# A change to a kernel

A Trainium2 kernel in raw Bass. Each change is traced through the code before it is run; then its result is given, and at the end why.

## The inputs

From the reference program:

~~~python
D_MODEL = 1024
BATCH = 1
SEQ = 512
DEPTH = 2
GRID_W = 64
CTX_LEN = 256
N_MIXERS = 2
N_CONV_LAYERS = (DEPTH + 1) // 2
N_ATTN_LAYERS = DEPTH // 2
CONV_WIDTH = 31
HEAD_DIM = 64
N_HEADS = D_MODEL // HEAD_DIM
N_KV_HEADS = N_HEADS // 4
GQA_GROUP = N_HEADS // N_KV_HEADS
QKV_DIM = (N_HEADS + 2 * N_KV_HEADS) * HEAD_DIM
WINDOW = 128
BLOCK = 128
ROPE_BASE = 10000.0
D_FF = 2816
FFN_CONV_WIDTH = 3
EPS = 1e-6
NEG = -1e30
DEPTH_2 = 1
MEM_LEN = 256
RMS_EPS = 1e-6
F_GROUPS = 8
F_GROUP_DIM = 64
F_WIDTH = F_GROUPS * F_GROUP_DIM
MLA_HEADS = 8
QK_NOPE_DIM = 64
QK_ROPE_DIM = 32
V_HEAD_DIM = 64
Q_LORA_RANK = 384
KV_LORA_RANK = 256
ROPE_THETA = 10000.0
Q_BLOCK = 128
MLA_OUT = MLA_HEADS * V_HEAD_DIM
MIX_WIDTH = F_WIDTH + MLA_OUT
IN_WIDTH = F_WIDTH + Q_LORA_RANK + KV_LORA_RANK + QK_ROPE_DIM
IN_SPLITS = (F_WIDTH, F_WIDTH + Q_LORA_RANK, F_WIDTH + Q_LORA_RANK + KV_LORA_RANK)
MEM_HEADS = 4
MEM_HEAD_DIM = D_MODEL // MEM_HEADS
N_EXPERTS = 16
CAPACITY_FACTOR = 2
def setup_inputs(seed=0):
    out = dict(first_inputs(seed))
    for name, value in second_inputs(seed + 1).items():
        if name != "x":
            out[name + "_2"] = value
    return out
def setup_inputs(seed=0):
    import zlib
    import numpy as np
    out = dict(_drawn_inputs(seed))
    spreads = {}
    factors = {'norm1_g': 3.033,
     'conv_b_pw1': 7.6,
     'conv_b_dw': 4.733,
     'conv_ln_g': 2.764,
     'conv_ln_b': 7.015,
     'conv_b_pw2': 5.133,
     'attn_sink': 64.0,
     'ffn_b_dw': 3.63,
     'g_mix_2': 4.56,
     'g_q_lat_2': 8.0,
     'g_kv_lat_2': 8.0,
     'g_mem_q_2': 8.0,
     'g_mem_kv_2': 8.0,
     'g_ffn_2': 4.058,
     'g_final_2': 8.017}
    for name, (base, spread) in spreads.items():
        noise = np.random.default_rng([zlib.crc32(name.encode()), seed]).standard_normal(out[name].shape)
        drawn = base * np.exp(spread * noise) if base else spread * noise
        out[name] = jnp.asarray(drawn.astype(out[name].dtype))
    for name, factor in factors.items():
        out[name] = (out[name] * factor).astype(out[name].dtype)
    return out
~~~

## The kernel

This version passes the check below. Parts that the changes do not touch are left out, as marked.

~~~python
import collections
import math
from contextlib import contextmanager
import numpy as np
import concourse.bass as bass
from concourse import mybir
F32 = mybir.dt.float32
F32R = mybir.dt.float32r
I32 = mybir.dt.int32
ACT = mybir.ActivationFunctionType
ALU = mybir.AluOpType
AX = mybir.AxisListType
P = 128
D = 1024
KD = D // P
HALF_K = KD // 2
LAT, CTX = 512, 256
TOK = LAT + CTX
# ... lines 19 to 56 left out
class Steps:
# ... lines 58 to 65 left out
    def wait(self):
        self.eng.wait_ge(self.sem, self.base + self.n)
class Program:
    def __init__(self, nc, dram):
        self.nc, self.dram = nc, dram
# ... lines 71 to 80 left out
        self.gap_landed = nc_sem("ada_gap_landed")
        self.expert_landed = [nc_sem(f"expert_landed{i}") for i in range(N_SLOTS)]
        first = self.expert_landed[-1].num + 1
# ... lines 84 to 87 left out
        self.small_end = base + 8192
        at = self.small_end
# ... lines 90 to 99 left out
        self.arena = at
        self.tmp = at + 2 * HID * TOK * 4
# ... lines 102 to 108 left out
        self.G1B = self.keep("G1B", [P, KD, 2], F32)
        self.SC = self.keep("SC", [P, KD, 32], F32)
        self.GAINS = self.keep("GAINS", [P, KD, 1], F32)
# ... lines 112 to 118 stand in the diff
        return self.nc.alloc_sbuf_tensor_at(name, shape, dtype, offset=offset)
    def keep(self, name, shape, dtype):
        t = self.at(name, shape, dtype, self.small)
        self.small += (4 * math.prod(shape[1:]) + 31) // 32 * 32
        assert self.small <= self.small_end, (name, self.small - self.small_end)
# ... lines 124 to 149 left out
        self.prog, self.at_, self.end = prog, (start + 31) // 32 * 32, end
# ... lines 151 to 157 left out
def run_units(eng, n, step):
    rounds = max((n - 4) // 4, 0)
    if rounds > 1:
        with eng.Fori(0, rounds) as i:
            for s in range(4):
                step(i, s)
    elif rounds == 1:
        for s in range(4):
            step(0, s)
    for u in range(4 * rounds, n):
        step(u // 4, u % 4)
def ahead(g, i, s, by):
    if isinstance(i, int) and 4 * i + s + by >= g.n:
        if g.next is None:
# ... lines 172 to 174 left out
def load_ahead(prog, sp, g, i, s):
    to, u = ahead(g, i, s, RAWS)
    if to is None:
# ... lines 178 to 182 left out
    to, _ = ahead(g, i, s, SPLITS)
    if to is None:
        return
    at = g.base + s + SPLITS
# ... lines 187 to 191 left out
    to, _ = ahead(g, i, s, SPLITS)
    if to is None:
        return
    at = g.base + s + SPLITS
# ... lines 196 to 212 left out
def multiply(prog, pe, g, i, s, xh, xl, segments, psum_free, before=0, ready=None):
    slot = (g.base + s) % SPLITS
    pe.wait_ge(prog.weights_lo, g.base + 4 * i + s + 1)
    pe.wait_ge(psum_free, before + 4 * i + s + 1)
# ... lines 217 to 228 left out
def multiply_all(prog, pe, g, xh, xl, segments, psum_free, ready, wait=lambda i, s: None, before=0):
    def step(i, s):
        wait(i, s)
        multiply(prog, pe, g, i, s, xh, xl, segments(4 * i + s), psum_free, before)
    if ready is None:
        run_units(pe, g.n, step)
        return
    multiply_first(prog, pe, g, xh, xl, segments, psum_free, ready, wait, before)
    rounds = max((g.n - 4) // 4, 0)
    for s in range(2, 4):
        step(0, s)
    if rounds > 1:
        with pe.Fori(1, rounds) as i:
            for s in range(4):
                step(i, s)
    for u in range(4 * max(rounds, 1), g.n):
        step(u // 4, u % 4)
def multiply_behind(prog, pe, g, xh, xl, segments, psum_free, ready, before):
    multiply(prog, pe, g, 0, 0, xh, xl, segments, psum_free, before, ready)
    for s in range(1, 4):
        multiply(prog, pe, g, 0, s, xh, xl, segments, psum_free, before)
    for u in range(4, g.n):
        multiply(prog, pe, g, u // 4, u % 4, xh, xl, segments, psum_free, before)
def multiply_first(prog, pe, g, xh, xl, segments, psum_free, ready, wait=lambda i, s: None, before=0):
    for s in range(2):
        pe.wait_ge(prog.weights_lo, g.base + s + 1)
        wait(0, s)
        pe.wait_ge(psum_free, before + s + 1)
    for k in range(g.k):
        ready(k)
        for s in range(2):
            slot = (g.base + s) % SPLITS
            wh, wl = (w[:, slot, k * P:(k + 1) * P] for w in (prog.WHI, prog.WLO))
            for n, (w, x) in enumerate(((wh, xh), (wh, xl), (wl, xh))):
                for a, b, at in products(segments(s)):
                    last = pe.matmul(prog.PS[:, (before + s) % 4, at:at + b - a], w, x[:, k, a:b], start=(k == 0 and n == 0),
# ... lines 265 to 267 left out
def load_first_slices(prog, sp):
    prog.first_ring = prog.at("ADAW_0", [P, ADA_RING, 4 * 512], F32, prog.arena + 45536)
    for n in range(2):
        sp.dma_start(prog.X[:, 4 * n:4 * n + 4, :], prog.dram["xT"][:, 4 * n:4 * n + 4, :]).then_inc(prog.x_landed[n], 16)
    for n in range(ADA_RING):
        sp.dma_start(prog.first_ring[:, n, :], prog.dram["ada"][n]).then_inc(prog.ada_first[n], 16)
def start(prog):
    loaded, consts, silu = prog.sem("loaded"), prog.sem("consts"), prog.sem("silu")
    with prog.block("start") as block:
        @block.sync
        def _(sp):
            sp.dma_start(prog.PRM[:], prog.dram["params"]).then_inc(loaded, 16)
            sp.dma_start(prog.IDENT[:], prog.dram["ident"]).then_inc(loaded, 16)
            sp.dma_start(prog.DELTA[:], prog.dram["delta"]).then_inc(loaded, 16)
# ... lines 282 to 288 left out
        def _(dve):
            dve.memset(prog.ONES[:], 1.0 / D).then_inc(consts, 1)
            dve.memset(prog.EPSC[:], EPS).then_inc(consts, 1)
# ... lines 292 to 298 stand in the diff
    return [tile[:, s, :] for s in range(ADA_RING)]
class Ada:
    def __init__(self, prog, first, end, ring, rows, products=None, turned_at=None, sem=None, landed=None, begun=0):
        self.prog, self.first, self.rounds, self.begun = prog, first, end - first, begun
        self.slots, self.rows = ring, rows
        self.n_slots = len(ring)
        self.products = [prog.PS[:, 0, 0:512]] * self.rounds if products is None else products
        self.turned_at = prog.PS[:, 2, 0:192] if turned_at is None else turned_at
        self.src = prog.dram["ada"]
        sem = sem or prog.sem
        self.landed = [sem(f"ada_landed{s}") for s in range(self.n_slots)] if landed is None else landed
        self.used, self.kept, self.turned = sem("ada_used"), sem("ada_kept"), sem("ada_turned")
        self.step = sem("ada_step")
    def load(self, sp, n):
        slot = (n - self.begun) % self.n_slots
        sp.dma_start(self.slots[slot], self.src[KD * self.first + n]).then_inc(self.landed[slot], 16)
    def load_first(self, sp):
        for n in range(self.begun, self.begun + self.n_slots):
            self.load(sp, n)
    def load_rest(self, sp):
        for n in range(self.n_slots, KD * self.rounds):
            sp.wait_ge(self.used, n - self.n_slots + 1)
            self.load(sp, n)
    def multiply_round(self, pe, i):
        if i >= 1:
            pe.wait_ge(self.kept, i)
        for k in range(KD):
            self.multiply_slice(pe, KD * i + k)
        self.turn_round(pe, i)
    def multiply_slice(self, pe, n):
        k, m = n % KD, n - self.begun
        pe.wait_ge(self.landed[m % self.n_slots], 16 * (m // self.n_slots + 1))
        for j in range(4):
            last = pe.matmul(self.products[n // KD][32 * j:32 * j + 32, :], self.prog.SC[:, k, :],
                             self.slots[m % self.n_slots][:, j * 512:(j + 1) * 512], start=(k == 0), stop=(k == KD - 1))
        last.then_inc(self.used, 1)
    def turn_round(self, pe, i):
        pe.wait_ge(self.kept, i + 1)
        at = 32 * (self.first + i)
        turned = self.turned_at[:, at:at + 32].rearrange("p (j c t) -> p c j t", j=4, c=4)
        for c in range(4):
            last = pe.matmul(turned[:, c, :, :], self.rows[:, c * P:(c + 1) * P], self.prog.prm("pick", 0, 8),
                             start=True, stop=True)
        last.then_inc(self.turned, 1)
    def keep_round(self, act, i):
        act.wait_ge(self.used, KD * (i + 1) - self.begun)
        if i >= 1:
            act.wait_ge(self.turned, i)
        act.activation(self.rows[:], self.products[i], ACT.Copy).then_inc(self.kept, 1)
    def finish(self, dve, parts, gains):
        prog = self.prog
        step = Steps(dve, self.step)
        dve.wait_ge(self.turned, self.rounds)
        for l, a, b in parts:
            bias = PARAMS[f"ada_b{l}"][0]
            step.did(dve.tensor_tensor(prog.MOD[l][:, 8 * a:8 * b, :].rearrange("p a b -> p (a b)"),
                                       self.turned_at[:, 96 * l + 16 * a:96 * l + 16 * b],
                                       prog.PRM[:, bias + 16 * a:bias + 16 * b], ALU.add))
        step.wait()
        for l, n in gains:
            step.did(dve.scalar_tensor_tensor(prog.GAIN[l][n][:], prog.MOD[l][:, 24 * n + 8:24 * n + 16, :], 1.0,
                                              prog.prm3(f"norm{n + 1}_{l}", 2), ALU.add, ALU.mult))
        if (0, 2, 6) in parts:
# ... lines 362 to 373 stand in the diff
        n = (b - a) // 4
        for j in range(4):
            yield slice(32 * j, 32 * j + 32), slice(at, at + n), slice(512 * t, 512 * t + n), a + j * n, a + (j + 1) * n
        at += n
def narrow_parts(segments):
    at = 0
# ... lines 380 to 383 left out
def sum_blocks(prog, pe, sums, x, segments, start, stop):
    for rows, _, cols, a, b in blocks(segments):
        last = pe.matmul(sums[rows, cols], prog.ONES[:, 0:32], x(a, b), start=start, stop=stop)
    return last
def spread_blocks(prog, pe, wide, narrow, segments):
    for rows, cols, _, a, b in blocks(segments):
        pick = prog.IDENT[:, rows.start:rows.start + 1].to_broadcast([P, P])
        last = pe.matmul(wide[:, a:b], pick, narrow[:, cols], start=True, stop=True)
    return last
def chunks_of(pe, norm):
    return norm and (lambda k: pe.wait_ge(norm.lo, k + 1))
class Norm:
    def __init__(self, prog, gain, shift, segments, reg=None):
        self.prog, self.gain, self.shift, self.segments = prog, gain, shift, segments
        self.tok = tok = segments[-1][1]
        self.out_hi, self.out_lo = prog.XNH, prog.XNL
        reg = reg or prog.region(prog.tmp, prog.top)
# ... lines 401 to 409 left out
        self.hi, self.lo = prog.sem("hi"), prog.sem("lo")
# ... lines 411 to 423 left out
    def chunks_on_scalar(self, act):
        for k in range(KD):
            act.wait_ge(self.normed, k + 1)
            if k >= 2:
                act.wait_ge(self.lo, k - 1)
            for t, (a, b) in enumerate(self.segments):
                ins = act.activation(self.scaled[:, k % 2, a:b], self.sq[:, k % 2, a:b], ACT.Identity,
                                     bias=0.0 if self.shift is None else self.shift[:, k, t:t + 1], scale=self.gain[:, k, t:t + 1])
# ... lines 432 to 434 left out
    def on_tensor(self, pe):
        self.sums_on_tensor(pe)
        self.spread_on_tensor(pe)
    def sums_on_tensor(self, pe):
        for k in range(KD):
            pe.wait_ge(self.squared, k + 1)
            sum_blocks(self.prog, pe, self.mean, lambda a, b: self.sq[:, k % 2, a:b], self.segments,
                       k == 0, k == KD - 1).then_inc(self.summed, 1)
    def spread_on_tensor(self, pe):
        pe.wait_ge(self.inverted, 1)
        spread_blocks(self.prog, pe, self.rstd, self.root_of, self.segments).then_inc(self.rstd_done, 1)
# ... lines 446 to 448 left out
    def on_vector(self, dve, behind_first=None):
        self.factor_on_vector(dve)
        dve.wait_ge(self.rstd_done, 1)
        for k in range(KD + 1):
# ... lines 453 to 458 left out
            if k >= 1:
                dve.wait_ge(self.hi, k)
                dve.tensor_tensor(self.out_lo[:, k - 1, 0:self.tok], self.scaled[:, (k - 1) % 2, :],
                                  f32(self.out_hi[:, k - 1, 0:self.tok]), ALU.subtract).then_inc(self.lo, 1)
class Squares:
    def __init__(self, prog, squares, total):
        self.prog, self.sq, self.total = prog, squares, total
        prog.squares = total
# ... lines 467 to 485 left out
class PreparedNorm(Norm):
# ... lines 487 to 496 left out
    def sums_on_tensor(self, pe):
        for j in range(self.count):
            last = pe.matmul(self.mean[:, j:j + 1], self.total[:, j * P:(j + 1) * P], self.prog.ONES[:, 0:1], start=True, stop=True)
        last.then_inc(self.summed, 1)
    def spread_on_tensor(self, pe):
        pe.wait_ge(self.diagonal, 1)
        for a, b in self.segments:
            last = pe.matmul(self.rstd[:, a:b], self.prog.ONES[:], self.diag[:, a:b], start=True, stop=True)
        last.then_inc(self.rstd_done, 1)
# ... lines 506 to 512 left out
def conv_tap(prog, dve, steps, chunk, tap, others=0):
# ... lines 514 to 521 left out
def gated_convolution(prog, g, before):
    with prog.block("pw1") as block:
        before = before(prog.region(prog.arena, prog.arena + 26624))
# ... lines 525 to 527 left out
        prog.convolved = lambda k: C[:, k, :] if k < DVE_CHUNKS else V[:, k, 0:CLEN]
        sig = reg.take("SIG", [P, 2, TOK])
        rows = prog.at("ADAR_2", [P, 512], F32, prog.small_end + 24576)
# ... lines 531 to 536 left out
        psum_free, sigmoid, gated, padded = prog.sem("psum_free"), prog.sem("sigmoid"), prog.sem("gated"), prog.sem("pad")
# ... lines 538 to 541 left out
        ring = prog.at("ADAW_2", [P, LATER_RING, 4 * 512], F32, prog.small_end + 2 * 24576)
        ada = Ada(prog, 1, 3, [ring[:, n, :] for n in range(LATER_RING)], rows)
        late_ring = prog.late_ring = [prog.at(f"ADAL{n}", [P, 4 * 512], F32, prog.arena + at)[:]
                                      for n, at in enumerate((71392, 39392, 47584))]
        PS = prog.PS
        first = Ada(prog, 0, 1, ring_of(prog.first_ring), prog.at("ADAR_0", [P, 512], F32, prog.arena + 79584),
                    sem=lambda n: prog.sem("first_" + n), landed=prog.ada_first)
# ... lines 549 to 551 left out
        def _(sp):
# ... lines 553 to 562 left out
            def step(i, s):
# ... lines 564 to 575 left out
            for n, slot in enumerate(late_ring):
                sp.dma_start(slot, prog.dram["ada"][3 * KD + n]).then_inc(prog.ada_landed[n], 16)
        @block.scalar
        def _(act):
            before.statistics_on_scalar(act, lambda k: act.wait_ge(prog.x_landed[k // 4], 16))
# ... lines 581 to 584 left out
            act.wait_ge(first.step, 2)
            before.chunks_on_scalar(act)
            prog.use_table_of(act, ACT.Sigmoid)
            def step(i, s):
# ... lines 589 to 622 left out
        def _(dve):
# ... lines 624 to 631 left out
            dve.wait_ge(before.lo, KD)
            for a, b in ((0, LAT_AT), (LAT_AT + LAT, CTX_AT), (CTX_AT + CTX, VROOM)):
                dve.memset(V[:, :, a:b], 0.0).then_inc(padded, 1)
            def step(i, s):
# ... lines 636 to 659 left out
            rounds = g.n // 4 - 1
# ... lines 661 to 669 left out
            ada.finish(dve, [(0, 2, 6)], [(0, 1)]).wait()
        @block.tensor
        def _(pe):
            def wait(i, s):
                if s % 2 == 0:
                    pe.wait_ge(gated, 2 * i + s // 2 + 1)
# ... lines 676 to 683 left out
            multiply_all(prog, pe, g, prog.XNH, prog.XNL, lambda u: BOTH, psum_free, chunks_of(pe, before), wait)
# ... lines 685 to 714 left out
class LayerNormSilu:
    def __init__(self, prog):
        self.prog = prog
        reg = prog.region(prog.arena + 58464, prog.arena + 71392)
        self.tmp = reg.take("TMP", [P, 2, TOK])
# ... lines 720 to 722 left out
        rows = reg.take("ADAR", [P, 512])
        self.ada = Ada(prog, 3, 4, prog.late_ring, rows, [prog.PS[:, 2, 0:512]], prog.PS[:, 0, 0:192], landed=prog.ada_landed)
# ... lines 725 to 732 left out
        self.hi, self.lo = prog.sem("hi"), prog.sem("lo")
    def on_scalar(self, act):
# ... lines 735 to 738 left out
        for k in range(KD):
# ... lines 740 to 742 left out
            for a, b, at in self.spans:
                ins = act.activation(self.tmp[:, k % 2, a:b], self.prog.convolved(k)[:, at:at + b - a], ACT.Square)
# ... lines 745 to 749 left out
        for k in range(KD):
            act.wait_ge(self.normed, k + 1)
            if k >= 2:
                act.wait_ge(self.lo, k - 1)
            act.activation(self.full[:, k % 2, :], self.tmp[:, k % 2, :], ACT.Silu, bias=self.prog.prm("ln_b", k),
# ... lines 755 to 757 left out
    def on_tensor(self, pe):
        for k in range(KD):
            chunk = lambda a, b: self.prog.convolved(k)[:, a:b] if a < LAT else self.prog.convolved(k)[:, CCTX + a - LAT:CCTX + b - LAT]
            last = sum_blocks(self.prog, pe, self.mean_sum, chunk, BOTH, k == 0, k == KD - 1)
        last.then_inc(self.summed, 1)
        pe.wait_ge(self.mean_kept, 1)
        spread_blocks(self.prog, pe, self.mean, self.narrow[:, 0, :], BOTH).then_inc(self.mean_done, 1)
        for k in range(KD):
            pe.wait_ge(self.squared, k + 1)
            sum_blocks(self.prog, pe, self.var, lambda a, b: self.tmp[:, k % 2, a:b], BOTH,
                       k == 0, k == KD - 1).then_inc(self.sq_summed, 1)
        for n in range(2):
            self.ada.multiply_slice(pe, n)
        pe.wait_ge(self.inverted, 1)
        spread_blocks(self.prog, pe, self.rstd, self.narrow[:, 1, :], BOTH).then_inc(self.rstd_done, 1)
        for n in range(2, 4):
            self.ada.multiply_slice(pe, n)
    def on_vector(self, dve):
# ... lines 776 to 783 left out
        for k in range(KD + 1):
            if k < KD:
                if k >= 2:
                    dve.wait_ge(self.act_full, k - 1)
                for a, b, at in self.spans:
                    ins = dve.tensor_tensor(self.tmp[:, k % 2, a:b], self.prog.convolved(k)[:, at:at + b - a], self.rstd[:, a:b], ALU.mult)
                ins.then_inc(self.normed, 1)
            if k >= 1:
                dve.wait_ge(self.hi, k)
                dve.tensor_tensor(self.prog.XNL[:, k - 1, :], self.full[:, (k - 1) % 2, :], f32(self.prog.XNH[:, k - 1, :]),
                                  ALU.subtract).then_inc(self.lo, 1)
def convolution_output(prog, g, gate, bias):
    with prog.block(g.name) as block:
        norm = LayerNormSilu(prog)
        ada = norm.ada
        psum_free, scaled = prog.sem("psum_free"), prog.sem("scaled")
        tmp = norm.tmp
        squares = squares_in_arena(prog, TOK)
        @block.sync
        def _(sp):
            for n in range(3, KD):
                sp.wait_ge(ada.used, n - 2)
# ... lines 806 to 811 stand in the diff
            for u in range(g.n):
                if u >= 1:
                    squares.on_scalar(act, u - 1, psum_free, 4 + u)
# ... lines 815 to 818 left out
                for t, a, b, at in pieces(BOTH):
                    ins = act.activation(tmp[:, u % 2, a:b], prog.PS[:, u % 4, at:at + b - a], ACT.Identity, bias=bias(u, t), scale=gate(u, t))
                ins.then_inc(scaled, 1)
                if u == 0:
                    ada.keep_round(act, 0)
            split_hi_ahead(prog, act, g, (g.n - 1) // 4, (g.n - 1) % 4)
            squares.on_scalar(act, g.n - 1, psum_free, 4 + g.n)
        @block.vector
        def _(dve):
            norm.on_vector(dve)
            for u in range(g.n):
                if u < g.n - 1:
                    split_lo_ahead(prog, dve, g, u // 4, u % 4)
                else:
                    squares.on_vector(dve, u - 1)
                    step = ada.finish(dve, [(1, 0, 2)], [(1, 0)])
                dve.wait_ge(scaled, u + 1)
                dve.tensor_tensor(prog.X[:, u, :], tmp[:, u % 2, :], prog.X[:, u, :], ALU.add).then_inc(psum_free, 1)
                if u < g.n - 1:
                    squares.on_vector(dve, u - 1)
                else:
                    split_lo_ahead(prog, dve, g, u // 4, u % 4)
            squares.on_vector(dve, g.n - 1)
            step.wait()
        @block.tensor
        def _(pe):
            norm.on_tensor(pe)
            pe.nop().then_inc(psum_free, 4)
            def ready(k):
                pe.wait_ge(norm.lo, k + 1)
                if k in (3, 6):
                    ada.multiply_slice(pe, 3 + k // 3)
            multiply_first(prog, pe, g, prog.XNH, prog.XNL, lambda u: BOTH, psum_free, ready)
            for n in range(6, KD):
                ada.multiply_slice(pe, n)
            pe.wait_ge(ada.kept, 1)
            for u in range(2, g.n):
                multiply(prog, pe, g, u // 4, u % 4, prog.XNH, prog.XNL, BOTH, psum_free)
# ... lines 857 to 862 stand in the diff
        squares = squares_in_arena(prog, segments[-1][1])
        @block.sync
        def _(sp):
# ... lines 866 to 868 left out
        def _(act):
            for u in range(g.n):
                split_hi_ahead(prog, act, g, u // 4, u % 4)
                squares.on_scalar(act, u, psum_free, 4 + u + 1)
        @block.vector
        def _(dve):
            for u in range(g.n):
                if u < g.n - 1:
                    split_lo_ahead(prog, dve, g, u // 4, u % 4)
                else:
                    squares.on_vector(dve, u - 1)
# ... lines 880 to 884 left out
                if u < g.n - 1:
                    squares.on_vector(dve, u - 1)
                else:
                    split_lo_ahead(prog, dve, g, u // 4, u % 4)
            squares.on_vector(dve, g.n - 1)
# ... lines 890 to 893 left out
def conv_ffn(prog, ups, downs, layer, segments, gate, before, follow=None, totals=None):
    tok = segments[-1][1]
    with prog.block("ffn") as block:
        norm = before()
        reg = prog.region(prog.arena, prog.tmp)
        HH, HL = reg.take("HH", [P, HID, tok], F32R), reg.take("HL", [P, HID, tok], F32R)
        Y = prog.region(prog.tmp, prog.top).take("Y", [P, 4, tok])
        psum_free = prog.sem("psum_free")
        centre, silu, tap = ([prog.sem(f"{n}{grp}") for grp in range(2)] for n in ("centre", "silu", "tap"))
        hidden, hid_hi, hid_lo = ([prog.sem(f"{n}{grp}") for grp in range(2)] for n in ("hidden", "hid_hi", "hid_lo"))
        per = ups[0].n + downs[0].n
        def first(grp, down):
# ... lines 906 to 924 stand in the diff
            @block.gpsimd
            def _(pool):
                after.on_gpsimd(pool)
        @block.scalar
        def _(act):
# ... lines 930 to 942 left out
            def down(grp, i, s):
                split_hi_ahead(prog, act, downs[grp], i, s)
                if grp == 1 and after is not None:
                    after.chunk_on_scalar(act, 4 * i + s)
# ... lines 947 to 952 stand in the diff
                run_units(act, downs[grp].n, lambda i, s: down(grp, i, s))
            if after is not None:
                after.on_scalar(act)
        @block.vector
        def _(dve):
# ... lines 958 to 980 left out
            def down(grp, i, s):
                g, at = downs[grp], first(grp, True)
                u = 4 * i + s
                ends = grp == 1 and squares is not None and u == g.n - 1
                if ends:
                    squares.on_vector(dve, u - 1)
# ... lines 987 to 993 left out
                if grp == 1 and after is not None:
# ... lines 995 to 997 left out
                elif grp == 1 and squares is not None:
                    squares.on_vector(dve, u - 1)
            dve.nop().then_inc(psum_free, 4)
            if after is not None:
                after.prepare_vector(dve)
            for grp in range(2):
                dve.nop().then_inc(hid_lo[grp], 2)
# ... lines 1005 to 1010 stand in the diff
            if squares is not None:
# ... lines 1012 to 1026 stand in the diff
    with prog.block("qkv") as block:
        reg = prog.region(prog.arena, prog.top)
        QT = prog.QT = reg.take("QT", [P, KD, LAT])
        KT = prog.KT = reg.take("KT", [P, 2, TOK])
# ... lines 1031 to 1033 left out
        prog.MASKS = reg.take("MASKS", [P, 2, 5 * BLOCK])
        AXIAL = late.take("AXIAL", [P, 2, LAT])
        ROT = late.take("ROT", [P, P])
        norm = before(late)
        behind = prog.region(late.at_, late.end)
        ring = late.take("ADAW", [P, LATER_RING, 4 * 512])
        rows = late.take("ADAR", [P, 512])
# ... lines 1041 to 1050 stand in the diff
        attention = window_attention(prog, behind, psum_free, lambda u: 4 + u + 1, loaded, roped, sined, ada)
        ahead_of_end = g.n - 4
        rotation = lambda r: upper(r % 2 if r < ahead_of_end else 2 + r % 2)
# ... lines 1054 to 1062 left out
        def _(sp):
            ada.load_first(sp)
            sp.dma_start(AXIAL[:], prog.dram["axial"]).then_inc(loaded, 16)
# ... lines 1066 to 1081 stand in the diff
        @block.tensor
        def _(pe):
            def turn_values(h):
# ... lines 1085 to 1088 left out
            def rotate(r):
# ... lines 1090 to 1094 left out
                pe.wait_ge(psum_free, 4 + first_turned + r + 1)
                if r == ahead_of_end:
                    pe.wait_ge(ada.step, 1)
# ... lines 1098 to 1104 stand in the diff
            pe.nop().then_inc(psum_free, 4)
            multiply_first(prog, pe, g, prog.XNH, prog.XNL, segments, psum_free, chunks_of(pe, norm))
            pe.wait_ge(ada.kept, 1)
            for u in range(2, g.n):
                if u in (4, 5):
                    pe.wait_ge(v_kept, u - 3)
                multiply(prog, pe, g, u // 4, u % 4, prog.XNH, prog.XNL, segments(u), psum_free)
                if u == 2:
                    turn_values(0)
# ... lines 1114 to 1123 stand in the diff
        @block.scalar
        def _(act):
            norm.on_scalar(act)
            ada.keep_round(act, 0)
            for u in range(g.n):
# ... lines 1129 to 1133 left out
                if u == 3:
                    for h in range(2):
                        act.wait_ge(v_turned, h + 1)
# ... lines 1137 to 1143 stand in the diff
        def _(pool):
            pool.wait_ge(loaded, 32)
            for r, t in enumerate(tiles):
# ... lines 1147 to 1154 left out
        def _(dve):
# ... lines 1156 to 1162 left out
                dve.tensor_tensor(tiles[r], part[:, r % 2, :], turned[:, r % 2, :], ALU.add).then_inc(roped, 1)
            norm.on_vector(dve)
            for u in range(g.n):
# ... lines 1166 to 1172 stand in the diff
            attention.maxima(dve, 0)
            rope(g.n - 4)
            attention.maxima(dve, 1)
# ... lines 1176 to 1180 left out
def window_attention(prog, reg, psum_free, kept, loaded, roped, sined, ada):
# ... lines 1182 to 1188 left out
    PS = prog.PS
# ... lines 1190 to 1213 left out
    def first_sinks(pool):
        pool.wait_ge(ada.turned, ada.rounds)
# ... lines 1216 to 1221 left out
    def scores(pe, n):
# ... lines 1223 to 1231 left out
        for h, rows in enumerate(halves):
            pe.matmul(PS[:, h, CTX:2 * CTX], prog.QT[rows, t, b * BLOCK:(b + 1) * BLOCK],
                      prog.KT[rows, t // 4, LAT:TOK], start=True, stop=True)
        for h, rows in enumerate(halves):
# ... lines 1236 to 1350 left out
def mixing_input(prog, w_in, q_up, kv_up, psum_free, base):
# ... lines 1352 to 1358 left out
    prog.mix_end = reg.at_
# ... lines 1360 to 1383 left out
    PS = prog.PS
    upper = lambda slot: PS[:, slot, 512:1024]
# ... lines 1386 to 1399 left out
    hi, lo = prog.sem("hi5"), prog.sem("lo5")
# ... lines 1401 to 1422 left out
    def prepare_sync(sp):
        sp.dma_start(X[:, :, LAT:TOK], prog.dram["memT"]).then_inc(mem_landed, 16)
# ... lines 1425 to 1447 left out
    def on_sync(sp):
        sp.wait_ge(prog.unit_done, w_in.base)
        sp.dma_start(POS[:], prog.dram["positions"]).then_inc(loaded, 16)
        sp.dma_start(ROT[:], prog.dram["rot_rope"]).then_inc(loaded, 16)
        sp.dma_start(GROUP_DFT[:], prog.dram["group_dft"]).then_inc(loaded, 16)
        sp.dma_start(WF[:], prog.dram["w_fourier"]).then_inc(loaded, 16)
        for v, (g, u) in enumerate(units_of):
            load_ahead(prog, sp, g, u // 4, u % 4)
            if v == 6:
                sp.wait_ge(m_kept, 1)
                sp.dma_start(DFT[:], prog.dram["dft"]).then_inc(late, 16)
        sp.wait_ge(late, 16)
        sp.wait_ge(mem_landed, 16)
    def on_tensor(pe):
# ... lines 1462 to 1482 left out
        def rotate(r):
# ... lines 1484 to 1487 left out
            pe.matmul(upper(bank), ROT[:], raw, start=True, stop=True).then_inc(rotated, 1)
# ... lines 1489 to 1531 left out
        pe.wait_ge(lo, 3)
# ... lines 1533 to 1543 left out
        pe.wait_ge(lo, 5)
# ... lines 1545 to 1551 left out
    def on_scalar(act):
# ... lines 1553 to 1558 left out
        def keep_fourier(f):
            act.wait_ge(f_made, f + 1)
            t, half = f // 2, f % 2
            act.activation(PT[:, t, :, 2 * half * P:(2 * half + 2) * P].rearrange("p n (c d) -> p c n d", c=2),
                           upper(f % 4).rearrange("p (c n d) -> p c n d", c=2, n=2), ACT.Copy).then_inc(f_kept, 1)
# ... lines 1564 to 1567 left out
        for v, (g, u) in enumerate(units_of):
# ... lines 1569 to 1576 left out
            if v == 2:
                act.wait_ge(wide, 1)
                act.activation(RSTD[:], upper(1), ACT.Copy).then_inc(rstd_kept, 1)
# ... lines 1580 to 1613 left out
        for r, (raw, _, v, _) in enumerate(roped):
# ... lines 1615 to 1618 left out
    def on_vector(dve):
        steps = Steps(dve, angle)
        def then(instruction):
            steps.did(instruction)
            steps.wait()
# ... lines 1624 to 1637 left out
        def scale_latents():
            dve.wait_ge(spread, 1)
            for k in range(6):
# ... lines 1641 to 1644 left out
                if k >= 1:
                    dve.wait_ge(hi, k)
                    dve.tensor_tensor(UL[:, k - 1, :], U[:, k - 1, :], f32(UH[:, k - 1, :]), ALU.subtract).then_inc(lo, 1)
        def rope(r):
# ... lines 1649 to 1652 left out
            dve.tensor_tensor(turned[:, r % 2, :], upper(bank), SIN[:], ALU.mult).then_inc(sined, 1)
# ... lines 1654 to 1670 left out
        def invert_roots():
# ... lines 1672 to 1674 left out
            mean.wait()
            mean.did(dve.tensor_tensor(ROOTS[:, 1, :], sums[:, 1, :], ROOTS[:, 0, :], ALU.mult))
            mean.wait()
# ... lines 1678 to 1680 left out
            mean.wait()
# ... lines 1682 to 1686 left out
        def rescale_chunk(k):
            dve.scalar_tensor_tensor(X[:, k, 0:LAT], X[:, k, 0:LAT], final[:, k, :], upper(0), ALU.mult, ALU.mult).then_inc(rescaled, 1)
# ... lines 1689 to 1725 left out
def latent_attention(prog):
    with prog.block("mla") as block:
# ... lines 1728 to 1738 left out
        PS, Y = prog.PS, prog.Y
# ... lines 1740 to 1750 left out
        def rows(i):
# ... lines 1752 to 1921 left out
def memory_inputs(prog, gemms):
    with prog.block("mem_in") as block:
# ... lines 1924 to 1932 left out
        PS, XNH, XNL = prog.PS, prog.XNH, prog.XNL
        upper = lambda slot: PS[:, slot, 512:1024]
# ... lines 1935 to 1940 left out
        first = [KD * n for n in range(4)]
        psum_free = prog.sem("psum_free")
        squared, gathered, summed, root = prog.sem("squared"), prog.sem("gathered"), prog.sem("summed"), prog.sem("root")
        inverted, spread, scaled = prog.sem("inverted"), prog.sem("spread"), prog.sem("scaled")
        hi, lo = prog.sem("hi"), prog.sem("lo")
# ... lines 1946 to 1962 left out
        def _(pe):
# ... lines 1964 to 2004 left out
            for v, (n, g, u) in enumerate(units_of):
# ... lines 2006 to 2008 left out
                else:
                    multiply(prog, pe, g, u // 4, u % 4, XNH, XNL, LATENT, psum_free, first[n],
                             (lambda k: pe.wait_ge(lo, k + 1)) if v == first[3] else None)
# ... lines 2012 to 2034 left out
        def _(act):
# ... lines 2036 to 2042 left out
            for v, (n, g, u) in enumerate(units_of):
# ... lines 2044 to 2064 left out
                if 0 <= v - first[2] - 1 < KD:
                    t = v - first[2] - 1
                    act.wait_ge(v_turned, t + 1)
                    act.activation(VT[:, t, :, :].rearrange("p c d -> p (c d)"), upper(3)[:, 0:CTX], ACT.Copy).then_inc(v_kept, 1)
# ... lines 2069 to 2077 left out
            for n in range(STEPS):
                act.wait_ge(turned, n + 1)
                act.activation(PT[:, n % 2, :], upper(2 + n % 2)[:, 0:CTX], ACT.Copy).then_inc(copied, 1)
# ... lines 2081 to 2087 left out
        def _(dve):
# ... lines 2089 to 2110 left out
            def low(k):
                dve.wait_ge(hi, k + 1)
                dve.tensor_tensor(XNL[:, k, 0:LAT], SQ[:, k, :], f32(XNH[:, k, 0:LAT]), ALU.subtract).then_inc(lo, 1)
# ... lines 2114 to 2171 left out
def ring_slots(units):
    slots, before, use = [], [], []
# ... lines 2174 to 2185 left out
class Moe:
    def __init__(self, prog):
        at = prog.small_end + 24576
# ... lines 2189 to 2191 left out
        ring = prog.small_end + 3 * 24576
# ... lines 2193 to 2195 left out
        self.S = prog.at("SLOTS", [P, LAT // P, KEPT_ROWS * CAPACITY], F32R, ring + 32768)
# ... lines 2197 to 2206 left out
        self.R = kept.take("R", [P, KD, P])
# ... lines 2208 to 2215 left out
        self.slots, self.before, self.use = ring_slots(UNITS)
def memory_output(prog, g):
    moe = prog.moe
    with prog.block("router") as block:
# ... lines 2220 to 2227 left out
        psum_free, landed, gained = prog.sem("psum_free"), prog.sem("landed"), prog.sem("gained")
        squared, summed, meant = prog.sem("squared"), prog.sem("summed"), prog.sem("meant")
        root, inverted, step = prog.sem("root"), prog.sem("inverted"), prog.sem("step")
        logitsT, logits_kept, logits = prog.sem("logitsT"), prog.sem("logits_kept"), prog.sem("logits")
        exped, probs, rows, rows_kept = (prog.sem(n) for n in ("exped", "probs", "rows", "rows_kept"))
        turned, scaled, hT_hi, hT_lo = (prog.sem(n) for n in ("turned", "scaled", "hT_hi", "hT_lo"))
        slots, slot_turned, gate_hi = (prog.sem(n) for n in ("slots", "sturned", "gate_hi"))
        PS, E = prog.PS, slice(0, EXPERTS)
        upper = lambda slot: PS[:, slot, 512:1024]
# ... lines 2237 to 2240 left out
        def _(sp):
            sp.dma_start(moe.R[:], prog.dram["router"]).then_inc(landed, 16)
            sp.dma_start(moe.IOTA[:], prog.dram["iota"]).then_inc(landed, 16)
# ... lines 2244 to 2257 left out
        def _(pe):
# ... lines 2259 to 2291 left out
            last.then_inc(rows, 1)
# ... lines 2293 to 2299 left out
        def _(act):
# ... lines 2301 to 2318 left out
            act.activation(RSTD[:], upper(1)[:, 0:NT], ACT.Sqrt, bias=prog.EPSC[:, 0:1]).then_inc(root, 1)
            prog.use_table_of(act, ACT.Exp)
            act.wait_ge(step, 3)
# ... lines 2322 to 2324 left out
            act.wait_ge(rows, 1)
# ... lines 2326 to 2339 left out
        def _(dve):
            steps = Steps(dve, step)
            def then(instruction):
                steps.did(instruction)
                steps.wait()
# ... lines 2345 to 2397 left out
def experts(prog, last_gain, out):
    moe = prog.moe
    with prog.block("moe") as block:
# ... lines 2401 to 2412 left out
        bank = lambda n: prog.PS[:, n // 2, n % 2 * 512:n % 2 * 512 + 512]
# ... lines 2414 to 2430 left out
        def _(sp):
            for g in range(N_SLOTS, UNITS):
                sp.wait_ge(done, moe.before[g] + 1)
# ... lines 2434 to 2439 left out
        def _(pe):
# ... lines 2441 to 2464 left out
            def scatter(e, pair):
# ... lines 2466 to 2470 left out
                for n, y in enumerate((YH, YL)):
                    for half in range(2):
                        rows = slice(64 * half, 64 * half + 64)
# ... lines 2474 to 2633 left out
    prog = Program(nc, dram)
# ... lines 2635 to 2643 left out
    prog.moe = Moe(prog)
# ... lines 2645 to 2662 left out
    for _, stage in stages:
# ... lines 2664 to 2709 left out
        for grp in range(2):
# ... lines 2711 to 2755 left out
    for grp in range(8):
# ... lines 2757 to 2782 left out
        at, n = PARAMS[name]
# ... lines 2784 to 2786 left out
def kernel(**inputs):
# ... lines 2788 to 2791 left out
    dram = {n: nc.dram_tensor(n, a.shape, mybir.dt.from_np(a.dtype), kind="ExternalInput").ap() for n, a in arrays.items()}
# ... lines 2793 to 2796 left out
~~~

## The check

Each version is built for the chip and then run in the instruction-level simulator with its race detector on. The run must end, and the outputs must be finite and agree with the reference within bounds. A version can fail by a data race, a semaphore race, a deadlock, NaN or inf, wrong values, a read of memory that it has not written, or a refusal by the build. The simulator fills memory that was never written with NaN and refuses most reads of bytes that still belong to an earlier tile.

## Change 1, to the kernel above

~~~diff
--- before.py
+++ after.py
@@ -112,7 +112,8 @@
         self.DELTA = self.keep("DELTA", [P, 32], F32)
         self.PS = nc.alloc_psum_tensor("PS", [P, 4, 1024], F32)
         self.gap_products = self.PS[:, 2, 512:1024]
-        self.gap_slices = [self.at(f"ADAG{n}", [P, 4 * 512], F32, self.small_end + 24576 + 8192 * n)[:] for n in range(GAP_SLICES)]
+        self.gap_slices = [[self.at(f"ADAG{r}_{n}", [P, 4 * 512], F32, at + 8192 * n)[:] for n in range(GAP_SLICES)]
+                           for r, at in ((5, self.arena + 9216), (4, self.small_end + 24576))]
     def at(self, name, shape, dtype, offset):
         size = 4 * math.prod(shape[1:])
         assert offset % 32 == 0 and offset + size <= self.top, (name, offset, size, self.top)
@@ -292,7 +293,7 @@
             dve.memset(prog.SC[:], 0.0).then_inc(consts, 1)
 ADA_RING = 4
 LATER_RING = 3
-GAP_ROUND, GAP_SLICES, GAP_FIRST = 4, 6, 4
+GAP_ROUNDS, GAP_SLICES, GAP_FIRST = (5, 4), 6, 4
 ADA_SLICES = 6 * D // 512
 ADA_ROUNDS = 2 * ADA_SLICES // 4
 def ring_of(tile):
@@ -362,12 +363,15 @@
             for t in range(2):
                 step.did(dve.tensor_tensor(prog.G1B[:, :, t], prog.MOD[0][:, 16:24, t], prog.prm("b_pw2", 0, 8), ALU.mult))
         return step
-def multiply_gap_slices(prog, pe, slices):
-    pe.wait_ge(prog.gap_landed, 16 * GAP_SLICES)
+def load_gap_slices(prog, sp, gap):
+    for n in range(GAP_SLICES):
+        sp.dma_start(prog.gap_slices[gap][n], prog.dram["ada"][KD * GAP_ROUNDS[gap] + n]).then_inc(prog.gap_landed, 16)
+def multiply_gap_slices(prog, pe, gap, slices):
+    pe.wait_ge(prog.gap_landed, 16 * GAP_SLICES * (gap + 1))
     for n in slices:
         for j in range(4):
             pe.matmul(prog.gap_products[32 * j:32 * j + 32, :], prog.SC[:, n, :],
-                      prog.gap_slices[n][:, j * 512:(j + 1) * 512], start=(n == 0), stop=False)
+                      prog.gap_slices[gap][n][:, j * 512:(j + 1) * 512], start=(n == 0), stop=False)
 def blocks(segments):
     at = 0
     for t, (a, b) in enumerate(segments):
@@ -806,6 +810,9 @@
                 ada.load(sp, n)
             for u in range(g.n):
                 load_ahead(prog, sp, g, u // 4, u % 4)
+                if u == 3:
+                    sp.wait_ge(ada.used, KD)
+                    load_gap_slices(prog, sp, 0)
         @block.scalar
         def _(act):
             norm.on_scalar(act)
@@ -857,6 +864,8 @@
                 if u == 6:
                     pe.wait_ge(psum_free, 4 + 5)
                     ada.turn_round(pe, 0)
+            pe.wait_ge(psum_free, 4 + g.n - 1)
+            multiply_gap_slices(prog, pe, 0, range(GAP_FIRST))
 def project(prog, g, xh, xl, segments, gate):
     with prog.block(g.name) as block:
         psum_free = prog.sem("psum_free")
@@ -906,19 +915,23 @@
             return per * grp + (ups[0].n if down else 0)
         after = follow and follow(psum_free, 2 * per)
         squares = totals and totals(prog, tok)
+        if squares is not None:
+            ada = Ada(prog, GAP_ROUNDS[0], GAP_ROUNDS[0] + 1, prog.gap_slices[0][:2], prog.at("ADAR_5", [P, 512], F32, prog.tmp + 13056),
+                      [prog.gap_products], prog.PS[:, 0, 224:416], begun=GAP_SLICES)
         def coef(grp, i, s, n):
             return prog.prm(f"ffn{layer}", (2 * HID * grp + 4 * i + s) * 4 + n)
         @block.sync
         def _(sp):
             if after is not None:
                 after.prepare_sync(sp)
+            if squares is not None:
+                ada.load_first(sp)
             for grp in range(2):
                 run_units(sp, ups[grp].n, lambda i, s: load_ahead(prog, sp, ups[grp], i, s))
                 run_units(sp, downs[grp].n, lambda i, s: load_ahead(prog, sp, downs[grp], i, s))
                 if grp == 1 and squares is not None:
                     sp.wait_ge(prog.unit_done, ups[1].base + ups[1].n)
-                    for n in range(GAP_SLICES):
-                        sp.dma_start(prog.gap_slices[n], prog.dram["ada"][KD * GAP_ROUND + n]).then_inc(prog.gap_landed, 16)
+                    load_gap_slices(prog, sp, 1)
             if after is not None:
                 after.on_sync(sp)
         if after is not None:
@@ -947,6 +960,8 @@
                 if grp == 1 and squares is not None:
                     squares.on_scalar(act, 4 * i + s, psum_free, 4 + first(1, True) + 4 * i + s + 1)
             norm.on_scalar(act)
+            if squares is not None:
+                ada.keep_round(act, 0)
             prog.use_table_of(act, ACT.Silu)
             for grp in range(2):
                 run_units(act, ups[grp].n, lambda i, s: up(grp, i, s))
@@ -1005,6 +1020,8 @@
             norm.on_vector(dve)
             for grp in range(2):
                 run_units(dve, ups[grp].n, lambda i, s: up(grp, i, s))
+                if grp == 0 and squares is not None:
+                    ada.finish(dve, [(1, 4, 6)], [(1, 1)]).wait()
                 run_units(dve, downs[grp].n, lambda i, s: down(grp, i, s))
             if after is not None:
                 after.on_vector(dve)
@@ -1012,15 +1029,25 @@
                 squares.on_vector(dve, KD - 1)
         @block.tensor
         def _(pe):
-            norm.on_tensor(pe)
+            def turn_kept(i, s):
+                if squares is not None and isinstance(i, int) and (i, s) == (0, 2):
+                    ada.turn_round(pe, 0)
+            norm.sums_on_tensor(pe)
+            if squares is not None:
+                multiply_gap_slices(prog, pe, 0, range(GAP_FIRST, GAP_SLICES))
+            norm.spread_on_tensor(pe)
+            if squares is not None:
+                for n in range(GAP_SLICES, KD):
+                    ada.multiply_slice(pe, n)
             for grp in range(2):
                 multiply_all(prog, pe, ups[grp], prog.XNH, prog.XNL, lambda u: segments, psum_free,
-                             None if grp else chunks_of(pe, norm), before=first(grp, False))
+                             None if grp else chunks_of(pe, norm), turn_kept if grp == 0 else lambda i, s: None,
+                             before=first(grp, False))
                 multiply_behind(prog, pe, downs[grp], HH, HL, segments, psum_free,
                                 lambda k: pe.wait_ge(hid_lo[grp], 2 + k + 1), first(grp, True))
             if squares is not None:
                 pe.wait_ge(psum_free, 4 + first(1, True) + KD - 1)
-                multiply_gap_slices(prog, pe, range(GAP_FIRST))
+                multiply_gap_slices(prog, pe, 1, range(GAP_FIRST))
             if after is not None:
                 after.on_tensor(pe)
 def window_qkv(prog, g, before):
@@ -1041,10 +1068,8 @@
         part, turned = norm.sq[:, :, 0:LAT], norm.scaled[:, :, 0:LAT]
         PS = prog.PS
         upper = lambda slot: PS[:, slot, 512:1024]
-        ada = Ada(prog, GAP_ROUND, ADA_ROUNDS, [ring[:, n, :] for n in range(LATER_RING)], rows, [upper(2), upper(3)],
-                  PS[:, 2, 512:704], begun=GAP_SLICES)
-        slices = {4: range(8, 11), 5: range(11, 14), 6: range(14, 16)}
-        turns = {4: 0, 9: 1}
+        ada = Ada(prog, GAP_ROUNDS[1], GAP_ROUNDS[1] + 1, [ring[:, n, :] for n in range(KD - GAP_SLICES)], rows,
+                  [prog.gap_products], PS[:, 2, 512:704], begun=GAP_SLICES)
         psum_free, loaded = prog.sem("psum_free"), prog.sem("loaded")
         v_turned, v_kept = prog.sem("v_turned"), prog.sem("v_kept")
         rotated, cosined, sined, roped = prog.sem("rotated"), prog.sem("cosined"), prog.sem("sined"), prog.sem("roped")
@@ -1066,16 +1091,9 @@
             sp.dma_start(ROT[:], prog.dram["rot_head"]).then_inc(loaded, 16)
             for u in range(2):
                 load_ahead(prog, sp, g, u // 4, u % 4)
-            for n in range(GAP_SLICES, KD):
-                sp.wait_ge(ada.used, n - GAP_SLICES + 1)
-                ada.load(sp, n + LATER_RING)
             for u in range(g.n):
                 if u + 2 < g.n:
                     load_ahead(prog, sp, g, (u + 2) // 4, (u + 2) % 4)
-                for n in slices.get(u, ()):
-                    if n + LATER_RING < KD * ada.rounds:
-                        sp.wait_ge(ada.used, n - GAP_SLICES + 1)
-                        ada.load(sp, n + LATER_RING)
             sp.wait_ge(ada.turned, ada.rounds)
             sp.dma_start(prog.MASKS[:], prog.dram["masks"]).then_inc(loaded, 16)
             sp.wait_ge(loaded, 48)
@@ -1098,7 +1116,7 @@
                     pe.wait_ge(ada.kept, ada.rounds)
                 pe.matmul(rotation(r), ROT[:], tiles[r], start=True, stop=True).then_inc(rotated, 1)
             norm.sums_on_tensor(pe)
-            multiply_gap_slices(prog, pe, range(GAP_FIRST, GAP_SLICES))
+            multiply_gap_slices(prog, pe, 1, range(GAP_FIRST, GAP_SLICES))
             norm.spread_on_tensor(pe)
             for n in range(GAP_SLICES, KD):
                 ada.multiply_slice(pe, n)
@@ -1114,10 +1132,8 @@
                     turn_values(1)
                 if u >= 3:
                     rotate(u - 3)
-                for n in slices.get(u, ()):
-                    ada.multiply_slice(pe, n)
-                if u in turns:
-                    ada.turn_round(pe, turns[u])
+                if u == 4:
+                    ada.turn_round(pe, 0)
             attention.scores(pe, 0)
             rotate(g.n - 3)
             attention.rest_on_tensor(pe)
@@ -1137,7 +1153,6 @@
                         act.activation(VT[:, :, h * P:(h + 1) * P], PS[:, h, 0:TOK].rearrange("p (c d) -> p c d", d=P),
                                        ACT.Copy).then_inc(v_kept, 1)
                 if u == 8:
-                    ada.keep_round(act, 1)
                     prog.use_table_of(act, ACT.Exp)
             attention.on_scalar(act, lambda: split_hi_ahead(prog, act, g, (g.n - 1) // 4, (g.n - 1) % 4))
         @block.gpsimd
@@ -1166,7 +1181,7 @@
                 if u >= 4:
                     rope(u - 4)
                 if u == 10:
-                    ada.finish(dve, [(1, 2, 6)], [(1, 1)]).wait()
+                    ada.finish(dve, [(1, 2, 4)], []).wait()
                 if u < g.n - 1:
                     split_lo_ahead(prog, dve, g, u // 4, u % 4)
             attention.prepare(dve)
~~~

### Trace

1. Hunks in order.
- Program: `gap_slices` becomes two sets of six 8192-byte tiles, set 0 at arena+9216, set 1 at small_end+24576 as before.
- Constants: `GAP_ROUNDS = (5, 4)`.
- Helpers: `load_gap_slices` and `multiply_gap_slices` take `gap`; the wait becomes 96*(gap+1).
- convolution_output, sync: after `load_ahead` for u=3, wait `ada.used` >= 8, then six loads.
- convolution_output, tensor: wait psum_free >= 4+g.n-1, then slices 0 to 3 of round 5 into PS[:,2,512:1024].
- conv_ffn: new `Ada` for round 5, rows at tmp+13056, turned_at PS[:,0,224:416]; sync loads slices 6 and 7; scalar keeps; vector finishes between ups and downs of group 0; tensor multiplies slices 4 to 7 and turns before unit 2.
- window_qkv: only round 4 remains, with one turn and one finish.

2. Set 0 bytes: arena+9216 to arena+58368. The later ring has slots at 39392 and 47584, ending at 55776, so set 0 overlaps two of them. Can a load overwrite a slot still being read? `sp.wait_ge(ada.used, KD)` requires all eight `last.then_inc(self.used, 1)`, so every ring read is complete. It closes.

3. Can set 0 overwrite `prog.convolved`? Slices 6 and 7 follow `multiply_first` on PE, whose `ready(7)` waits `norm.lo` >= 8. The eighth `lo` follows `hi` 8, which follows `normed` 8. The statistics readers are earlier in the chain (`sq_summed`, `rstd_done`). So the convolution output is dead. LayerNormSilu scratch starts at 58464, above 58368. Two 768-column chunks and one total make 9216 bytes, the offset chosen; the placement inside `squares_in_arena` is left out.

4. Does the sync wait deadlock? `used` = 8 needs slices 3 to 7, whose loads precede the u loop on sync, and units 0 and 1. The wait sits after load_ahead of u=3. Nothing printed makes units 0 and 1 need a raw load from u=4 on. No cycle appears.

5. Gap products in the convolution block: unit 6 is the last in slot 2. PE's nop gives 4, each unit gives 1, and g.n=8 makes the wait 11, reached when unit 6's X add completes. That add follows `scaled` 7, so ACT has read slot 2. Unit 7 sits in slot 3. It closes. Slice 0 has start=True for four column tiles, so all quadrants of bank 5 are initialised.

6. gap_landed: 96 after the first set, waited in full by PE; the second set is issued in the ffn block and waited at 192. Six DMAs share the semaphore, but each wait needs the complete total. It closes.

7. Slices 6 and 7 land in `gap_slices[0][:2]`. Slices 0 and 1 were read in the previous block; slices 4 and 5 occupy other tiles. `multiply_slice` with begun=6: m=0,1, each `landed` waits 16. `keep_round` waits `used` >= 8-6 = 2. Counts match. Slices 4 to 7 accumulate with start=False in bank 5; the bank of the norm's mean and rstd is left out, but the passing qkv block already holds bank 5 across the same sums and spread calls.

8. HH and HL overlap set 0. HID is 11, so each takes 33792 bytes. Their first writes follow products of unit 0, which follow all Ada slices on PE in order. It closes. Rows at tmp+13056 lie above Y, which ends at tmp+12288; the norm's sq, scaled and a 192-column narrow tile would total 13056. `top` is left out, so the space sum cannot be formed.

9. turn_kept: `multiply_first` calls wait(0,0) and wait(0,1), which do nothing; step(0,2) calls `turn_round`. Column at = 32*5 = 160, so the write is PS[:,0,384:416], bank 0. `kept` >= 1 protects the rows and bank 5 before unit 2 writes slot 2. But what holds bank 0 at that moment? Unit 0 of ups[0], with before=0, wrote slot 0.

10. Is unit 0's slot free before the turn? `turn_round` waits only on `kept`, raised by ACT before any `up` step. Unit 2's psum_free wait comes after the turn and asks for 3, which the initial 4 satisfies. No psum_free >= 5 precedes the turn. So the readers of unit 0's result, working from slot 0 once its last matmul is done, are unordered with the four turn matmuls.

11. Are the bytes disjoint? The choice of 224 puts the turn at exactly 384, which fits products split as 384+384 columns; `products` is left out. If the first piece ran to 512, the turn would overwrite live data of unit 0. If it ends at 384, bytes are disjoint but the bank is shared. The Trainium skill's PSUM page says TensorE writing and ScalarE or VectorE reading one bank and quadrant at once collides even at disjoint columns. The turn covers all 128 partitions, so every quadrant is involved.

12. Timing: after unit 0's last matmul, PE has only unit 1's final chunk left, about six matmuls, before the turn. The consumer must read 768 columns per partition and the tap work follows. An overlap is likely. The exact reader lines of `up` are left out.

13. The finish: DVE reads PS[:,0,384:416] after its group-0 ups. With before=11, down unit 1 uses slot (11+1)%4 = 0. Its psum_free wait of 13 needs only nine units freed. With the 384 split the data survives units 4 and 8, since start clears bits and not data; the bank is again shared.

14. Finish values: (1,4,6) reads 96+64 to 96+96, that is 160 to 192 of turned_at, matching. GAIN[1][1] uses MOD[1][:,32:40], inside it. In qkv (1,2,4) reads 128 to 160, matching round 4. `ada.step` reaches 1, and PE's rotate waits for 1. `turned` and `kept` waits use rounds=1. These close.

15. Removed qkv loads: the ring has two slots and load_first issues n=6 and 7, the only slices multiplied from it. The second keep and second turn are gone with their waits. No count dangles.

16. Ranking: the bookkeeping of slices, rounds and semaphores closes. The open fault is the turn into bank 0 beside unit 0's readers. If the detector judges PSUM by bytes only and the split is at 384, the version would pass; by bank, it is refused as a data race. The forecast is a PSUM conflict, held with moderate confidence.

Verdict before the run: it fails with a data race (chance of passing: 46 in 100).

### Result

The version failed with a data race.

~~~text
PsumBankConflict: PSUM bank conflict (core 0): Activation READ(PS) and the earlier PE WRITE(PS) both use PSUM bank 0, partitions 0-31, and nothing orders them: the earlier instruction is PE instruction #1908 and engine Activation is only synchronized with PE instructions through #1898.
Prior Instruction I-4516 :  PE Matmult out=[dt.float32@PS_set+390:[[4096, 128], [8, 4], [1, 2]]] in=[dt.float32@PRM_55_set+1011:[[1019, 128], [1, 8]], dt.float32@ADAR_5_3031_set+384:[[512, 128], [1, 128]]] start_tensor_calc=True stop_tensor_calc=True tile_size=(128, 128) tile_position=(0, 0)  update:S[ada_turned_3]++1
Current Instruction I-3287 : ACT Activation out=[dt.float32@Y_3_3028_set:[[3072, 128], [1, 768]]] in=[dt.float32@PS_set:[[4096, 128], [512, 2], [1, 384]], dt.float32@PRM_55_set:R[Activation_tmp_3279][[1019, 128], [1, 1]], dt.float32@PRM_55_set:R[Activation_tmp_3285][[1019, 128], [1, 1]], 0] func=ActivationFunctionType.Identity  update:S[centre0_3]++1
~~~

## Trying a fix

Step 10 found it: PE #1908 is the turn at `PS+390`, and Activation's `centre0_3` read of unit 0 in bank 0 is synchronized only through #1898. The turn takes an idle bank: slot 3's, held until `ada.step` reaches 1.

~~~diff
--- before.py
+++ after.py
@@ -918,5 +918,5 @@
         if squares is not None:
             ada = Ada(prog, GAP_ROUNDS[0], GAP_ROUNDS[0] + 1, prog.gap_slices[0][:2], prog.at("ADAR_5", [P, 512], F32, prog.tmp + 13056),
-                      [prog.gap_products], prog.PS[:, 0, 224:416], begun=GAP_SLICES)
+                      [prog.gap_products], prog.PS[:, 3, 0:192], begun=GAP_SLICES)
         def coef(grp, i, s, n):
             return prog.prm(f"ffn{layer}", (2 * HID * grp + 4 * i + s) * 4 + n)
@@ -1019,8 +1019,8 @@
                 dve.nop().then_inc(hid_lo[grp], 2)
             norm.on_vector(dve)
+            if squares is not None:
+                ada.finish(dve, [(1, 4, 6)], [(1, 1)]).wait()
             for grp in range(2):
                 run_units(dve, ups[grp].n, lambda i, s: up(grp, i, s))
-                if grp == 0 and squares is not None:
-                    ada.finish(dve, [(1, 4, 6)], [(1, 1)]).wait()
                 run_units(dve, downs[grp].n, lambda i, s: down(grp, i, s))
             if after is not None:
@@ -1033,4 +1033,6 @@
                 if squares is not None and isinstance(i, int) and (i, s) == (0, 2):
                     ada.turn_round(pe, 0)
+                if squares is not None and isinstance(i, int) and (i, s) == (0, 3):
+                    pe.wait_ge(ada.step, 1)
             norm.sums_on_tensor(pe)
             if squares is not None:
~~~

The turn now writes bank 6 after `norm.lo` 8 and `kept` 1, before unit 3 uses slot 3; DVE reads it before its ups, and unit 3 waits for `ada.step` 1. Units 0 and 1 need no DVE up, since `multiply_first` interleaves them, so the new wait closes no cycle. The remaining risk is a left-out reader of slot 3, or a fault in the qkv block that the first one hid. Passing is likely. Chance of passing: 85 in 100.

The patched version passed the check.

The pass confirms that the turn in slot 3, `finish` ahead of the DVE ups and the wait for `ada.step` hold together; it was not run on a chip. No hunk was tested alone. The patch cures the fault and keeps the whole change. It gives up `finish` behind the group 0 ups: DVE's first up now waits for the turn. That this closes no cycle rested on left-out `SPLITS` and `up` lines. The interleaving in `multiply_first` is not what spares units 0 and 1 a DVE up: their `psum_free` waits ask for 1 and 2, which the initial 4 meets, and their weights must have been split before the ups.

## Why change 1 failed

The message and the Trainium skill's PSUM page decide by bank and partitions, not by address, so disjoint columns need an order too. The page says that such an overlap raises PSUM_COLLISION and spoils reads; a chip is exposed if the two coincide in time. Before the change no turn ran in the ffn block, and each unit's product waited for its `psum_free` count in `multiply` or `multiply_first` before writing its slot.

The trace in hindsight. Step 13's `before=11`, and with it the down unit and the waits it counts, is likely false. The message's reader takes its `PRM` operands at register-held offsets, so `up` likely ran inside `Fori`, which `run_units` uses only for 12 units or more. The `2 * HID * grp` in `coef` suggests 22 units, which would put down unit 2, not 1, in slot 0. Steps 9 to 11 decided the case and hold. Step 12's six remaining matmuls plus four turns match the gap from #1898 to #1908.

The result settles step 11's open split as 384 + 384, and step 16's doubt: the checker judges by bank. Steps 11 and 12 rested on left-out `products` and `up` lines; step 13 on the left-out slot arithmetic of `multiply`.

In the patched version `finish` reads slot 3 before the ups, and unit 3 waits for `ada.step`.

To carry over. When a change puts small matmul outputs into spare columns of a PSUM slot that another engine is still draining, check for a wait on that drain by bank and quadrant; disjoint columns do not suffice.
